# A change to a kernel

A Trainium2 kernel in raw Bass. Each change is traced through the code before it is run; then its result is given, and at the end why.

## The inputs

From the reference program:

~~~python
D_MODEL = 1024
BATCH = 1
SEQ = 128
DEPTH = 2
DEC_BATCH = 1
DEC_SEQ = 256
PAST_LEN = 128
GRID_W = 64
CHUNK = 128
Q_BLOCK = 128
SGU_GROUPS = 4
SGU_WIDTH = 256
MLA_HEADS = 4
MLA_Q_LORA = 256
MLA_KV_LORA = 128
MLA_NOPE = 64
MLA_ROPE = 32
MLA_V = 64
NA_HEADS = 4
NA_HEAD_DIM = 64
NA_WIN_ROWS = 8
NA_WIN_COLS = 16
DIFF_HEADS = 4
DIFF_QK_DIM = 64
DIFF_V_DIM = 2 * DIFF_QK_DIM
N_BRANCHES = 4
PEER_HEADS = 8
PEER_N_KEYS = 128
PEER_N_EXPERTS = PEER_N_KEYS * PEER_N_KEYS
PEER_KEY_DIM = 256
PEER_TOPK = 16
PEER_TOKEN_BLOCK = 128
ROPE_THETA = 10000.0
LN_EPS = 1e-6
NEG_BIG = -1e30
DEEPNORM_ALPHA = (2 * DEPTH) ** 0.25
DEEPNORM_BETA = (8 * DEPTH) ** -0.25
SPLITS = (SGU_WIDTH, SGU_WIDTH,
          MLA_Q_LORA, MLA_KV_LORA, MLA_ROPE,
          NA_HEADS * NA_HEAD_DIM, NA_HEADS * NA_HEAD_DIM, NA_HEADS * NA_HEAD_DIM,
          DIFF_HEADS * 2 * DIFF_QK_DIM, DIFF_HEADS * 2 * DIFF_QK_DIM, DIFF_HEADS * DIFF_V_DIM)
IN_WIDTH = sum(SPLITS)
~~~

The reference program's inputs, by name, type and shape:

~~~text
x_prompt: float32 [1, 128, 1024]
x_sample: float32 [1, 256, 1024]
cache_mla_ckv: float32 [1, 2, 128, 128]
cache_mla_krope: float32 [1, 2, 128, 32]
cache_na_k: float32 [1, 2, 128, 4, 64]
cache_na_v: float32 [1, 2, 128, 4, 64]
cache_diff_k: float32 [1, 2, 128, 4, 128]
cache_diff_v: float32 [1, 2, 128, 4, 128]
c: float32 [1, 1024]
c_ctx: float32 [1024]
w_mod: float32 [2, 1024, 6144]
b_mod: float32 [2, 6144]
w_in: float32 [2, 1024, 3232]
sgu_norm_g: float32 [2, 256]
sgu_w: float32 [2, 4, 128, 128]
sgu_b: float32 [2, 4, 128]
mla_q_norm_g: float32 [2, 256]
mla_w_uq: float32 [2, 256, 384]
mla_kv_norm_g: float32 [2, 128]
mla_w_ukv: float32 [2, 128, 512]
na_rpb: float32 [2, 4, 15, 31]
diff_lambda_q1: float32 [2, 64]
diff_lambda_k1: float32 [2, 64]
diff_lambda_q2: float32 [2, 64]
diff_lambda_k2: float32 [2, 64]
diff_norm_g: float32 [2, 128]
w_branch_a: float32 [2, 256, 1024]
w_branch_b: float32 [2, 256, 1024]
w_branch_c: float32 [2, 256, 1024]
w_branch_d: float32 [2, 512, 1024]
w_gate: float32 [2, 1024, 4096]
b_gate: float32 [2, 4096]
w_out: float32 [2, 1024, 1024]
ln1_g: float32 [2, 1024]
ln1_b: float32 [2, 1024]
peer_w_q: float32 [2, 1024, 2048]
peer_subkeys: float32 [2, 8, 2, 128, 128]
peer_u: float32 [2, 16384, 1024]
peer_v: float32 [2, 16384, 1024]
ln2_g: float32 [2, 1024]
ln2_b: float32 [2, 1024]
~~~

## The kernel

This version passes the check below. Parts that the changes do not touch are left out, as marked.

~~~python
from contextlib import ExitStack
import math
import numpy as np
import concourse.bass as bass
from concourse import mybir
F32 = mybir.dt.float32
I32 = mybir.dt.int32
U32 = mybir.dt.uint32
ALU = mybir.AluOpType
ACT = mybir.ActivationFunctionType
AX = mybir.AxisListType
P = 128
D = 1024
KD = D // P
DEPTH = 2
NT = 3
GRID_W = 64
EPS = 1e-6
ALPHA = (2 * DEPTH) ** 0.25
HEADS = 4
NOPE, ROPE, MV = 64, 32, 64
MQK = NOPE + ROPE
NA_D = 64
DQK, DV = 64, 128
PH, TOPK, NKEYS = 8, 16, 128
NEXP = NKEYS * NKEYS
KSEL = PH * TOPK
NEG_BIG = -1e30
LOWEST = -3.0e38
IN_W = 3232
AU, AV, CQ, CKV, KR, NQ, NK, NV, DQ, DK, DVO = 0, 256, 512, 768, 896, 928, 1184, 1440, 1696, 2208, 2720
C_CKV, C_KR, C_NK, C_NV, C_DK, C_DV, C_W = 0, 128, 160, 416, 672, 1184, 1696
OUT_A, OUT_B, OUT_C, OUT_D = 0, 256, 512, 768
# ... lines 34 to 36 left out
W_SLOT = 1024
W_RING = 6
TT_FIRST = [0, 3, 7, 11]
B_NQ, B_NK, B_DQ, B_DK, TT_BLOCKS = 3, 5, 7, 11, 15
TT_SRC = [[CQ, CQ + 128, CKV], [NQ, NQ + 128, NK, NK + 128],
          [DQ + 128 * i for i in range(4)], [DK + 128 * i for i in range(4)]]
TT_CACHE = {0: [(2, C_CKV)], 1: [(2, C_NK), (3, C_NK + 128)], 3: [(i, C_DK + 128 * i) for i in range(4)]}
BRANCH_K = [2, 2, 2, 4]
HEAD_LAG = 2
P_BUFS = 6
SMALL_UQ, SMALL_KV = 0, 1
S_UKV, S_SW = 0, 512
STAGES = [(0, (0,)), (0, (1, 2)), (1, (0,)), (1, (1, 2))]
LATENT, CONTEXT = (1, 3), (0, 2)
EXPERT_TILES = [(0, 0), (0, 1), (0, 2), (1, 0), (1, 1), (1, 2)]
TILE_NO = {lt: n for n, lt in enumerate(EXPERT_TILES)}
TILES = len(EXPERT_TILES)
ALL_EXPERTS = KSEL * TILES
SMALL = 8
TIGHT = (0, 3)
PAIR = 2
STEP_EXPERTS = [tuple(range(e, e + PAIR)) for e in range(0, ALL_EXPERTS, PAIR)]
ALL_STEPS = len(STEP_EXPERTS)
STEP_OF = {e: g for g, es in enumerate(STEP_EXPERTS) for e in es}
FIRST_STEP = [STEP_OF[KSEL * n] for n in range(TILES)] + [ALL_STEPS]
def done_at(tight, packed):
    out = []
    for g, es in enumerate(STEP_EXPERTS):
        n = es[0] // KSEL
        at = g + (tight if n in TIGHT else packed)
        out.append(max(at, out[-1] + (g == FIRST_STEP[n])) if out else at)
    return out
GELU_AT, WTS_AT, DIAG_AT, SUM_AT = done_at(1, 1), done_at(2, 1), done_at(3, 2), done_at(4, 2)
PLACES = SUM_AT[-1] + 1
def steps_at(when):
    out = [[] for _ in range(PLACES)]
    for p, g in enumerate(when):
        out[g].append(p)
    return out
GELU_IN, WTS_IN, DIAG_IN, SUM_IN = steps_at(GELU_AT), steps_at(WTS_AT), steps_at(DIAG_AT), steps_at(SUM_AT)
V_LAG = 6
U_SMALL, V_SMALL = 4, 7
RINGS = U_SMALL + V_SMALL
MORE = 5
PACKED = RINGS // 2 + MORE
MORE_AT = 13184
def row_slots():
    slot, use, before, uses, last = {}, {}, {}, {}, {}
    for n in range(TILES):
        for k in range(KSEL):
            e = KSEL * n + k
            if n in TIGHT:
                takes = [("u", e, k % U_SMALL, (k % U_SMALL,)), ("v", e, U_SMALL + k % V_SMALL, (U_SMALL + k % V_SMALL,))]
            else:
                c = 2 * ((k + RINGS // 2) % PACKED)
                takes = [("uv", e, RINGS + c // 2, (c, c + 1) if c < RINGS - 1 else (c + 1, c + 2))]
            for what, e, at, cells in takes:
                key = (what, e)
                slot[key] = at
                uses[at] = use[key] = uses.get(at, 0) + 1
                before[key] = [x for i, x in enumerate(last.get(c) for c in cells) if x and x not in [last.get(c) for c in cells[:i]]]
                for c in cells:
                    last[c] = key
    return slot, use, before
ROW_SLOT, ROW_USE, ROW_BEFORE = row_slots()
def rows_of_dot(e):
    return ("u" if e // KSEL in TIGHT else "uv", e)
def rows_of_sum(e):
    return ("v" if e // KSEL in TIGHT else "uv", e)
M_BANKS = 6
HEAD_GROUPS = 4
HG = PH // HEAD_GROUPS
TOPK_PIECES = 15
BEST_PIECE = 11
def spread(ap, axis, n):
    shape = list(ap.shape)
    shape[axis] = n
    return ap.broadcast_to(shape)
def heads_of(m):
    return [(i, kind, h) for kind in "BCD" for i in range(len(STAGES[m][1])) for h in range(HEADS)]
def head_step(m, w):
    heads = heads_of(m)
    scores = [("s", m, w, n) for n in range(2 if heads[w][1] == "D" else 1)] if w < len(heads) else []
    pt = [("pt", m, w - HEAD_LAG)] if 0 <= w - HEAD_LAG < len(heads) else []
    o = [("o", m, w - HEAD_LAG - 1)] if w > HEAD_LAG else []
    return scores, pt + o
def branch_items(m, b):
    ot = [("ot", m, b, k) for k in range(BRANCH_K[b])]
# ... lines 125 to 135 left out
def gates_first(m):
    return [("gate", m, 0, n) for n in range(4)]
def middle_order(m):
    heads = heads_of(m)
    per = len(heads) // 3
    for w in range(len(heads) + HEAD_LAG + 1):
# ... lines 142 to 144 left out
        if i == 0:
# ... lines 146 to 149 left out
            for n, x in enumerate(late):
                share[wait + n * (steps - wait) // len(late)].append(x)
        yield from scores
        yield from share[i]
        yield from rest
def mod_stage(l):
    return CONTEXT[l]
def modt(l, j):
    return ("modt", mod_stage(l), j, l)
def mod_by_vector(l, j):
    return l == 0 and j >= 4
def mod_items(l, parts):
    out, parts = [], list(parts)
    for n, j in enumerate(parts):
        if mod_by_vector(l, j):
            out += [("macc", mod_stage(l), j, k, l) for k in range(2)] + [modt(l, j)]
        else:
            out += [("mod", mod_stage(l), j, l)] + ([modt(l, parts[n - 1])] if n else [])
    return out if mod_by_vector(l, parts[-1]) else out + [modt(l, parts[-1])]
def stage_items(m):
    l, tiles = STAGES[m]
    T = len(tiles)
# ... lines 172 to 204 left out
    def proj(j):
        return [("proj", 1, j, i) for i in range(len(latent))]
# ... lines 207 to 221 left out
WORK = work()
PLACE = {x: n for n, x in enumerate(WORK)}
def cost(x):
    T = len(STAGES[x[1]][1])
    return {"mod": 7, "modt": 1, "macc": 6, "hT": 1, "proj": 7, "norms": 12 * T, "gate": 1.8 * T, "sgu": 1, "tt": 1,
            "mq": 2, "kv": 1, "mqt": 1, "mkt": 1, "s": 1.5, "pt": 1, "o": 1, "ot": 1, "br": 0.6 * T, "outs": 8, "gb": 1.5,
            "mix": 7, "ln1": 9, "h2T": 2, "h2": 1, "pq": 1.8 * T, "ps": 1, "topk": 12 / HEAD_GROUPS}.get(x[0], 0)
def deal(first, last, steps):
    total = sum(cost(x) for x in WORK[first:last])
    out, done, n = [], 0.0, first
    for i in range(len(steps)):
        while n < last and done < total * (i + 1) / len(steps):
            done += cost(WORK[n])
            n += 1
        out.append(n)
    return out
def schedule():
    at = [0] * PLACES
    begin = [PLACE[("begin", m)] for m in range(4)] + [len(WORK)]
    spare, start = 12, 4
    for m in CONTEXT:
        n0 = TILE_NO[(STAGES[m][0], 0)]
        lo = FIRST_STEP[n0]
        body = range(lo + (start if m else 0), FIRST_STEP[n0 + 1])
        first = begin[m + 1] if m else PLACE[("topk", m, 0, 1, 3)]
        for n in range(lo, body.start):
            at[n] = begin[m + 1]
        for n, place in zip(body, deal(first, PLACE[("topk", m + 1, 0, 0, 0)], body)):
            at[n] = place
        first, last = PLACE[("topk", m + 1, 0, 1, 2)], begin[min(m + 3, 4)]
        body = range(FIRST_STEP[n0 + 1], FIRST_STEP[n0 + (3 if m == 0 else 2)] - spare)
        for n, place in zip(body, deal(first, last, body)):
            at[n] = place
        for n in range(body.stop, min(FIRST_STEP[n0 + 3] + start, PLACES)):
            at[n] = last
    assert at == sorted(at)
    return at
def finish_items(n):
    return [("fsum", n)] + [("fg", n, q) for q in range(2)] + [("fin", n)] + [("fl", n, q) for q in range(4)]
FINISH_AT = {SUM_AT[FIRST_STEP[n + 1] - 1]: n for n in range(TILES)}
def program():
    at, g, out = schedule(), 0, []
    for place in range(len(WORK) + 1):
        while g < len(at) and at[g] <= place:
            out.append(("step", g))
            if g in FINISH_AT:
                out += finish_items(FINISH_AT[g])
            g += 1
        out += WORK[place:place + 1]
    return out
PROGRAM = program()
LATENT_SHARE = {"proj": (1, 1), "mix": (1, 1), "pq": (1, 1), "gate": (1, 1), "br": (1, 1), "ps": (1, 1), "h2": (1, 1),
                "s": (2, 3), "pt": (2, 3), "o": (2, 3), "ot": (2, 3), "tt": (2, 3), "kv": (2, 3), "mqt": (2, 3), "mkt": (2, 3)}
def vector_sums():
    at, out = schedule(), []
    for e in range(ALL_EXPERTS):
        k, place = e % KSEL, at[SUM_AT[STEP_OF[e]]]
        x = WORK[place] if place < len(WORK) else ("end", -1)
        n, of = LATENT_SHARE.get(x[0], (0, 1)) if x[1] in LATENT else (0, 1) if x[0] in ("topk", "norms", "ln1") else (1, 4)
        out.append(SMALL <= k and (k + 1) * n // of > k * n // of)
    return out
VECTOR_SUM = vector_sums()
def by_vector(e):
    return VECTOR_SUM[e]
SUM_NO, _sums = [], {True: 0, False: 0}
for _e in range(ALL_EXPERTS):
    SUM_NO.append(_sums[by_vector(_e)])
    _sums[by_vector(_e)] += 1
def sums_before(e, vector):
    return sum(by_vector(i) == vector for i in range(e))
XN_NO, _made = {}, 0
for _x in WORK:
    if _x[0] == "begin":
        for _i in range(len(STAGES[_x[1]][1])):
            _made += 1
            XN_NO["hT", _x[1], _i] = _made
    elif _x[0] == "ln1":
        _made += 1
        XN_NO["h2T", _x[1], _x[2]] = _made
EXPERT_WORK = ("step", "fsum", "fg", "fin", "fl")
FIXED_BY = {"proj": "a", "gate": "a", "sgu": "v", "mq": "v", "kv": "a", "mqt": "v", "mkt": "a", "pt": "a", "ot": "a",
            "gb": "a", "o": "v", "br": "v", "mix": "v", "fg": "a", "fl": "v"}
def evacuator(x):
    kind = x[0]
    if kind in ("hT", "h2T", "h2", "ps"):
        return "av"[x[3] % 2]
    if kind == "pq":
        return "av"[x[2] % 2]
    if kind in ("mod", "modt"):
        return "a" if x[3] else "v"
    if kind == "tt":
        return "v" if x[3] == 0 else "a"
    if kind == "s":
        i, what, h = heads_of(x[1])[x[2]]
        return "v" if what == "C" and x[1] in LATENT else "p"
    return FIXED_BY[kind]
NO_PSUM = ("begin", "macc", "norms", "outs", "ln1_rows", "ln1", "topk", "step", "fsum", "fin")
ITEMS = [x for x in PROGRAM if x[0] not in NO_PSUM]
INDEX = {x: n for n, x in enumerate(ITEMS)}
EVAC_BY = [evacuator(x) for x in ITEMS]
EVAC_COUNT = []
_seen = {"v": 0, "a": 0, "p": 0}
for _w in EVAC_BY:
    _seen[_w] += 1
    EVAC_COUNT.append(_seen[_w])
ROWS = [x[1:] for x in WORK if x[0] == "s"]
ROW_NO = {x: n for n, x in enumerate(ROWS)}
LOCAL = {x: n - ROW_NO[(x[0], 0, 0)] for n, x in enumerate(ROWS)}
D_HEADS = [x for x in ROWS if heads_of(x[0])[x[1]][1] == "D" and x[2] == 0]
C_HEADS = [x for x in ROWS if heads_of(x[0])[x[1]][1] == "C" and x[0] in LATENT]
SLOTS = []
# ... lines 333 to 352 left out
SLOT_OF = {s: n for n, s in enumerate(SLOTS)}
HEAD_SLOTS = W_RING + RINGS * D // W_SLOT
HEAD_LAST = max(n for n, s in enumerate(SLOTS) if s[1] == 0)
# ... lines 356 to 379 left out
        of = BRANCH_K[s[2]] // 2
# ... lines 381 to 386 left out
PACK = ([("mod", j, q) for j in range(12) for q in range(4)] + [("in", j, q) for j in range(7) for q in range(4)]
# ... lines 388 to 390 left out
PACK_OF = {s: n for n, s in enumerate(PACK)}
def slot_width(s):
    if s[0] == "small" and s[2] == SMALL_UQ:
        return 768
    if s[0] == "in":
        return 2 * min(512, IN_W - 512 * s[2])
    return W_SLOT
# ... lines 398 to 403 left out
        def take(n):
            at[0] += n
            return at[0] - n
        def region(o, n):
            assert o + n <= words
            return work[:, o:o + n]
# ... lines 410 to 412 left out
        self.proj = region(po, T * IN_W).rearrange("p (t n) -> p t n", t=T)
# ... lines 414 to 453 left out
        self.ln1 = region(po + D, 2 * D)
# ... lines 455 to 467 left out
M_WORDS = 25952
HEAD_BASE = 10560
def build(nc, a, outs):
    with ExitStack() as ctx:
        def sb(name, words, dt=F32):
            return ctx.enter_context(nc.sbuf_tensor(name, [P, words], dt))
        def sem(name):
            return ctx.enter_context(nc.semaphore(name))
# ... lines 476 to 490 left out
        acc = sb("acc", D)
# ... lines 492 to 494 left out
        wts = sb("wts", SMALL)
        ring = sb("ring", RINGS * D)
        psum = ctx.enter_context(nc.psum_tensor("psum", [P, 8, 512], F32))
        ident = consts[:, K_ID:K_ID + P]
        ones = consts[:, K_ON:K_ON + 1]
        VIEW = [Views(work, M_WORDS, len(tiles), 0 if m else HEAD_BASE) for m, (_, tiles) in enumerate(STAGES)]
        def pair_of_rows(key):
            c = 2 * (ROW_SLOT[key] - RINGS) * D
            return ring[:, c:c + 2 * D] if c + 2 * D <= RINGS * D else work[:, MORE_AT + c - 2 * (RINGS // 2) * D:MORE_AT + c - 2 * (RINGS // 2) * D + 2 * D]
        def row(what, e):
            if e // KSEL in TIGHT:
                c = ROW_SLOT[(what, e)] * D
                return ring[:, c:c + D]
            both = pair_of_rows(("uv", e))
            return both[:, 0:D] if what == "u" else both[:, D:2 * D]
        def weights(n, width):
            p = W_PLACE[n]
            if p < W_RING:
                return wring[:, p * W_SLOT:p * W_SLOT + width]
            return ring[:, (p - W_RING) * W_SLOT:(p - W_RING) * W_SLOT + width]
        def h2_of(t):
            return h2a[:, :] if t == 0 else VIEW[LATENT[0]].h2[:, t - 1, :]
        setup_loaded, silu_done = sem("setup_loaded"), sem("silu_done")
        psum_full, dve_evac, act_evac, probs_ready = sem("psum_full"), sem("dve_evac"), sem("act_evac"), sem("probs_ready")
        w_ready = [sem(f"w_ready{i}") for i in range(HEAD_SLOTS)]
        part_used = sem("part_used")
        rows_in, cache_in, bias_in, ln1_in = (sem(n) for n in ("rows_in", "cache_in", "bias_in", "ln1_in"))
        stored, y_stored = sem("stored"), sem("y_stored")
        dve_step = sem("dve_step")
        macc_ready, xn_ready, norms_ready, new_ready, kb_ready = (
            sem(n) for n in ("macc_ready", "xn_ready", "norms_ready", "new_ready", "kb_ready"))
        cols_ready = sem("cols_ready")
        lam_in, lam_out, sq_in, sq_out, psq_in, psq_out = (sem(n) for n in ("lam_in", "lam_out", "sq_in", "sq_out", "psq_in", "psq_out"))
        negmax_ready, weights_ready = sem("negmax_ready"), sem("weights_ready")
        outs_ready, merge_done, x_ready = sem("outs_ready"), sem("merge_done"), sem("x_ready")
        best_ready, gate_exp, experts_ready = sem("best_ready"), sem("gate_exp"), sem("experts_ready")
        got = [sem(f"got{i}") for i in range(RINGS + PACKED)]
        dots_ready, gelu_ready, wts_ready, diags_made, rows_added, rows_acc = (
            sem(n) for n in ("dots_ready", "gelu_ready", "wts_ready", "diags_made", "rows_added", "rows_acc"))
        sums_ready, sums_free = sem("sums_ready"), sem("sums_free")
        def bank(name):
            return psum[:, INDEX[name] % M_BANKS, :]
        def full(eng, name):
            eng.wait_ge(psum_full, INDEX[name] + 1)
        def evacuated(eng, name):
            n = INDEX[name]
            eng.wait_ge({"v": dve_evac, "a": act_evac, "p": probs_ready}[EVAC_BY[n]], probs_count(name) if EVAC_BY[n] == "p" else EVAC_COUNT[n])
        def probs_count(name):
            return ROW_NO[name[1:]] + 1
        def all_evacuated(eng, names_):
            for who in "va":
                last = [n for n in names_ if EVAC_BY[INDEX[n]] == who]
                if last:
                    evacuated(eng, max(last, key=lambda n: INDEX[n]))
        def key_blocks(m):
            return list(range(VIEW[m].blocks))
        with nc.Block() as block:
            @block.sync
            def _(sp):
                for t in range(NT):
                    src = a["x_prompt"][0] if t == 0 else a["x_sample"][0, (t - 1) * P:t * P, :]
                    sp.dma_start(x[:, t, :], src).then_inc(setup_loaded, 16)
                sp.dma_start(consts[:, :], a["consts"]).then_inc(setup_loaded, 16)
                sp.dma_start(silu, a["cond"]).then_inc(setup_loaded, 16)
                for l in range(DEPTH):
                    sp.dma_start(cols[:, l, :], a["cols"][l]).then_inc(setup_loaded, 16)
                for n, s in enumerate(SLOTS):
                    if W_BEFORE[n] is not None:
                        before = SLOTS[W_BEFORE[n]]
                        if before in PART_NO:
                            sp.wait_ge(part_used, PART_NO[before])
                        elif before[0] == "mod" and mod_by_vector(before[2], before[3]):
                            sp.wait_ge(macc_ready, before[3] - 3)
                        else:
                            full(sp, last_item(before))
                    width = slot_width(s)
                    l, key = (s[2], (s[0],) + s[3:]) if s[0] == "mod" else (STAGES[s[1]][0], (s[0],) + s[2:])
                    sp.dma_start(weights(n, width), a["wpack"][l, PACK_OF[key], :, 0:width]).then_inc(w_ready[W_PLACE[n]], 16)
                for n, (l, t) in enumerate(EXPERT_TILES):
                    if l == DEPTH - 1:
                        sp.wait_ge(x_ready, n + 1)
                        sp.dma_start(outs[0][0] if t == 0 else outs[1][0, (t - 1) * P:t * P, :], x[:, t, :]).then_inc(y_stored, 16)
                sp.wait_ge(y_stored, 16 * NT)
                sp.wait_ge(stored, 16 * 6 * DEPTH)
            @block.tensor
            def _(pe):
                pe.wait_ge(setup_loaded, 16 * 7)
                pe.wait_ge(silu_done, 1)
                def slot(s, k):
                    n = SLOT_OF[s]
                    pe.wait_ge(w_ready[W_PLACE[n]], 16 * W_USE[n])
                    return weights(n, slot_width(s)).rearrange("p (k n) -> p k n", k=k)
                def room(name):
                    if INDEX[name] >= M_BANKS:
                        evacuated(pe, ITEMS[INDEX[name] - M_BANKS])
                    return bank(name)
                def expert_step(g):
                    for e in [e for p in SUM_IN[g] for e in STEP_EXPERTS[p] if not by_vector(e)]:
                        if e % KSEL == 0 and e:
                            pe.wait_ge(sums_free, e // KSEL)
                        pe.wait_ge(got[ROW_SLOT[rows_of_sum(e)]], 16 * ROW_USE[rows_of_sum(e)])
                        pe.wait_ge(diags_made, SUM_NO[e] + 1)
                        for q in range(2):
                            last = nc.tensor.matmul(psum[:, 6 + q, :], wdiag[:, SUM_NO[e] % SMALL, :], row("v", e)[:, 512 * q:512 * (q + 1)],
                                                    start=(e % KSEL == 0), stop=False)
                        last.then_inc(rows_added, 1)
                def expert_work(it):
                    kind, n = it[0:2]
                    if kind == "step":
                        expert_step(n)
                    elif kind == "fsum":
                        pe.wait_ge(rows_acc, sums_before(KSEL * (n + 1), True))
                        for q in range(2):
                            last = nc.tensor.matmul(psum[:, 6 + q, :], ident, acc[:, 512 * q:512 * (q + 1)], start=False, stop=True)
                        last.then_inc(sums_ready, 1)
                    elif kind in ("fg", "fl"):
# ... lines 611 to 616 left out
                        for k in range(4):
                            col = modT[l][:, 40 + 4 * q + k, c:c + 1] if kind == "fg" else cols[:, l, C_L2 + 4 * q + k:C_L2 + 4 * q + k + 1]
                            last = nc.tensor.matmul(out[:, k * P:(k + 1) * P], spread(col, 1, P), ident, start=True, stop=True)
                        last.then_inc(psum_full, 1)
                for it in PROGRAM:
# ... lines 622 to 627 left out
                    T, N = v.T, v.N
# ... lines 629 to 749 left out
                    elif kind == "kv":
# ... lines 751 to 753 left out
                        nc.tensor.matmul(out, v.TT[:, 2, b * P:(b + 1) * P], small[:, S_UKV:S_UKV + 512],
                                         start=True, stop=True).then_inc(psum_full, 1)
                    elif kind == "mqt":
                        i = it[2]
# ... lines 758 to 770 left out
                    elif kind == "s":
# ... lines 772 to 783 left out
                        else:
                            lo = 64 * n
                            q, k = v.TT[lo:lo + 64, B_DQ + h, i * P:(i + 1) * P], v.TT[lo:lo + 64, B_DK + h, 0:nk]
                        nc.tensor.matmul(out[:, 0:nk], q, k, start=True, stop=True).then_inc(psum_full, 1)
                    elif kind == "pt":
                        w = it[2]
# ... lines 790 to 838 left out
                    elif kind == "pq":
                        c = it[2]
                        out = room(it)
                        w = slot(("pq", m, c), KD)
                        for k in range(KD):
                            last = nc.tensor.matmul(out[:, 0:N], w[:, k, :], v.hT[:, k, :], start=(k == 0), stop=(k == KD - 1))
                        last.then_inc(psum_full, 1)
                    elif kind == "ps":
                        i, q = it[2:]
                        out = room(it)
                        sub = slot(("sub", m, q // 2), 8)
                        if (i, q) == (0, 0):
                            all_evacuated(pe, [("pq", m, c) for c in range(16)])
                        for n in range(4):
                            c = 4 * q + n
                            last = nc.tensor.matmul(out[:, n * P:(n + 1) * P], v.qT[:, c, i * P:(i + 1) * P], sub[:, c % 8, :], start=True, stop=True)
                        last.then_inc(psum_full, 1)
            @block.scalar
            def _(act):
                act.wait_ge(setup_loaded, 16 * 7)
                nc.scalar.activation(silu, silu, ACT.Silu).then_inc(silu_done, 1)
                def taken(ins):
                    return ins.then_inc(act_evac, 1)
                sq, psq = [0], [0]
                def square_roots(width, scale):
                    sq[0] += 1
                    act.wait_ge(sq_in, sq[0])
                    nc.scalar.activation(stat[:, 16:16 + width], stat[:, 0:width], ACT.Sqrt,
                                         bias=consts[:, K_EPS:K_EPS + 1], scale=scale).then_inc(sq_out, 1)
                def expert_step(g):
                    for p in GELU_IN[g]:
                        es = STEP_EXPERTS[p]
                        act.wait_ge(dots_ready, es[-1] + 1)
                        s = es[0] % SMALL
                        nc.scalar.activation(acts[:, s:s + len(es)], dots[:, s:s + len(es)], ACT.Gelu).then_inc(gelu_ready, 1)
                    for p in DIAG_IN[g]:
                        act.wait_ge(wts_ready, p + 1)
                        for e in STEP_EXPERTS[p]:
                            if by_vector(e):
                                continue
                            d = SUM_NO[e]
                            if d >= SMALL:
                                act.wait_ge(rows_added, d - SMALL + 1)
                            nc.scalar.activation(wdiag[:, d % SMALL, :], ident, ACT.Identity, scale=wts[:, e % SMALL:e % SMALL + 1])\
                                .then_inc(diags_made, 1)
                def expert_work(it):
                    kind, n = it[0:2]
                    if kind == "step":
                        expert_step(n)
                    elif kind == "fg":
                        q = it[2]
                        if q == 0:
                            act.wait_ge(sums_ready, n + 1)
                        full(act, it)
                        taken(nc.scalar.copy(acc[:, 512 * q:512 * (q + 1)], bank(it)))
                    elif kind == "fin":
                        psq[0] += 1
                        act.wait_ge(psq_in, psq[0])
                        nc.scalar.activation(pstat[:, 1:2], pstat[:, 0:1], ACT.Sqrt, bias=consts[:, K_EPS:K_EPS + 1]).then_inc(psq_out, 1)
                def shift_scale(it, sh, sc):
                    kind, m, i, q = it
                    l, tiles = STAGES[m]
                    c = min(tiles[0], 1)
                    full(act, it)
                    evacuated(act, modt(l, 3 if kind == "hT" else 9))
                    for k in range(4):
                        n = 4 * q + k
                        last = nc.scalar.activation(VIEW[m].hT[:, n, i * P:(i + 1) * P], bank(it)[:, k * P:(k + 1) * P], ACT.Identity,
                                                    bias=modT[l][:, sh + n, c:c + 1], scale=modT[l][:, sc + n, c:c + 1])
                    taken(last)
                for it in PROGRAM:
# ... lines 910 to 915 left out
                    T, N = v.T, v.N
# ... lines 917 to 1018 left out
                    elif kind == "ln1_rows":
                        full(act, ("ot", m, 3, 3))
                        act.dma_start(v.ln1, a["rows"][l:l + 1, R_L1G:R_W].broadcast_to([P, 2 * D])).then_inc(ln1_in, 16)
                    elif kind == "gb":
                        full(act, it)
# ... lines 1024 to 1037 left out
                    elif kind == "topk" and it[4] == BEST_PIECE:
                        t = tiles[it[2]]
                        act.wait_ge(best_ready, HEAD_GROUPS * TILE_NO[(l, t)] + it[3] + 1)
                        gt = gates[:, t * KSEL + it[3] * HG * TOPK:t * KSEL + (it[3] + 1) * HG * TOPK]
                        nc.scalar.activation(gt, gt, ACT.Exp).then_inc(gate_exp, 1)
            @block.vector
            def _(dve):
                dve.wait_ge(setup_loaded, 16 * 7)
                steps = [0]
                def step(ins):
                    steps[0] += 1
                    ins.then_inc(dve_step, 1)
                def sync():
                    dve.wait_ge(dve_step, steps[0])
                def link(ins):
                    step(ins)
                    sync()
                def taken(ins):
                    return ins.then_inc(dve_evac, 1)
                sq, psq = [0], [0]
                def roots(width):
                    sync()
                    sq[0] += 1
                    dve.sem_inc(sq_in, 1)
                    dve.wait_ge(sq_out, sq[0])
                    link(nc.vector.reciprocal(stat[:, 32:32 + width], stat[:, 16:16 + width]))
                bn = stat[:, 160:256]
                def mean_var(slot_, src, width):
                    nb = (width + 511) // 512
                    part = bn[:, 12 * (slot_ % 3):12 * (slot_ % 3) + 6 * nb]
                    for i in range(nb):
                        step(nc.vector.bn_stats(part[:, 6 * i:6 * i + 6], src[:, i * (width // nb):(i + 1) * (width // nb)]))
                    sync()
                    link(nc.vector.bn_aggr(bn[:, 36 + 2 * slot_:38 + 2 * slot_], part))
                    step(nc.vector.tensor_copy(stat[:, slot_:slot_ + 1], bn[:, 37 + 2 * slot_:38 + 2 * slot_]))
                def expert_step(g):
                    for e in [e for p in SUM_IN[g] for e in STEP_EXPERTS[p] if by_vector(e)]:
                        add_row(e)
                    if g < ALL_STEPS:
                        n = STEP_EXPERTS[g][0] // KSEL
                        l, t = EXPERT_TILES[n]
                        if g == FIRST_STEP[n]:
                            m = [n_ for n_, (l_, ts) in enumerate(STAGES) if l_ == l and t in ts][0]
                            evacuated(dve, ("h2", m, STAGES[m][1].index(t), 0))
                            evacuated(dve, ("h2", m, STAGES[m][1].index(t), 1))
                        for e in STEP_EXPERTS[g]:
                            u, key = row("u", e), rows_of_dot(e)
                            dve.wait_ge(got[ROW_SLOT[key]], 16 * ROW_USE[key])
                            nc.vector.tensor_tensor_reduce(u, u, h2_of(t), 1.0, 0.0, ALU.mult, ALU.add,
                                                           dots[:, e % SMALL:e % SMALL + 1]).then_inc(dots_ready, 1)
                    for p in WTS_IN[g]:
                        e, size = STEP_EXPERTS[p][0], len(STEP_EXPERTS[p])
                        s, tk = e % SMALL, EXPERT_TILES[e // KSEL][1] * KSEL + e % KSEL
                        dve.wait_ge(gelu_ready, p + 1)
                        if e >= SMALL:
                            dve.wait_ge(diags_made, sums_before(e - SMALL + size, False))
                        if e >= SMALL and sums_before(e - SMALL + size, True):
                            dve.wait_ge(rows_acc, sums_before(e - SMALL + size, True))
                        nc.vector.tensor_tensor(wts[:, s:s + size], acts[:, s:s + size], gates[:, tk:tk + size], ALU.mult).then_inc(wts_ready, 1)
                def add_row(e):
                    n, w, v_row = e // KSEL, wts[:, e % SMALL:e % SMALL + 1], row("v", e)
                    dve.wait_ge(wts_ready, STEP_OF[e] + 1)
                    dve.wait_ge(got[ROW_SLOT[rows_of_sum(e)]], 16 * ROW_USE[rows_of_sum(e)])
                    if SUM_NO[e] == sums_before(KSEL * n, True):
                        if n:
                            dve.wait_ge(sums_ready, n)
                        ins = nc.vector.tensor_scalar(acc[:, :], v_row, w, None, ALU.mult)
                    else:
                        dve.wait_ge(rows_acc, SUM_NO[e])
                        ins = nc.vector.scalar_tensor_tensor(out=acc[:, :], in0=v_row, scalar=w, in1=acc[:, :], op0=ALU.mult, op1=ALU.add)
                    ins.then_inc(rows_acc, 1)
                def expert_work(it):
                    kind, n = it[0:2]
# ... lines 1111 to 1115 left out
                    if kind == "fg":
# ... lines 1117 to 1119 left out
                        evacuated(dve, it)
                        link(nc.vector.tensor_tensor(psum[:, 6 + q, :], psum[:, 6 + q, :], acc[:, 512 * q:512 * (q + 1)], ALU.mult))
                        xs = x[:, t, 512 * q:512 * (q + 1)]
                        link(nc.vector.scalar_tensor_tensor(out=xs, in0=xs, scalar=ALPHA, in1=psum[:, 6 + q, :], op0=ALU.mult, op1=ALU.add))
                        if q:
                            dve.sem_inc(sums_free, 1)
                    elif kind == "fin":
                        for i in range(2):
# ... lines 1128 to 1148 left out
                def normalised(m, i, k):
                    nc.vector.tensor_scalar(VIEW[m].xn[:, i, :], x[:, STAGES[m][1][i], :], bn[:, 36 + 2 * k:37 + 2 * k], stat[:, 32 + k:33 + k],
                                            ALU.subtract, ALU.mult).then_inc(xn_ready, 1)
                def shift_scale(it, sh, sc):
                    kind, m, i, q = it
                    l, tiles = STAGES[m]
                    c = min(tiles[0], 1)
                    full(dve, it)
                    evacuated(dve, modt(l, 3 if kind == "hT" else 9))
                    for k in range(4):
                        n = 4 + k
                        last = nc.vector.tensor_scalar(VIEW[m].hT[:, n, i * P:(i + 1) * P], bank(it)[:, k * P:(k + 1) * P],
                                                       modT[l][:, sc + n, c:c + 1], modT[l][:, sh + n, c:c + 1], ALU.mult, ALU.add)
                    taken(last)
# ... lines 1163 to 1183 left out
                def rotate(dst, src, t, groups, half, kc, ks, hold):
                    cs = spread(consts[:, kc + (t - 1) * half:kc + t * half].unsqueeze(1), 1, groups)
                    sn = spread(consts[:, ks + (t - 1) * half:ks + t * half].unsqueeze(1), 1, groups)
                    x1, x2 = src[:, :, 0:half], src[:, :, half:2 * half]
                    bufs = [hold[:, i * groups * half:(i + 1) * groups * half].rearrange("p (g n) -> p g n", g=groups) for i in range(4)]
                    for b_, (u, w) in zip(bufs, [(x1, cs), (x2, sn), (x2, cs), (x1, sn)]):
                        step(nc.vector.tensor_tensor(b_, u, w, ALU.mult))
                    sync()
                    step(nc.vector.tensor_tensor(dst[:, :, 0:half], bufs[0], bufs[1], ALU.subtract))
                    return nc.vector.tensor_tensor(dst[:, :, half:2 * half], bufs[2], bufs[3], ALU.add)
                def norms(m):
                    v, (l, tiles) = VIEW[m], STAGES[m]
                    T = v.T
# ... lines 1197 to 1231 left out
                    if m in CONTEXT:
# ... lines 1233 to 1243 left out
                        link(nc.vector.tensor_scalar(rows[:, R_DG:R_DG + P], rows[:, R_DG:R_DG + P], cols[:, l, C_LI + 1:C_LI + 2], None, ALU.mult))
                def ln1(m, i):
                    v, (l, tiles) = VIEW[m], STAGES[m]
                    xt = x[:, tiles[i], :]
                    if i == 0:
                        dve.wait_ge(ln1_in, 16 * (m + 1))
                    mean_var(0, xt, D)
                    roots(1)
                    link(nc.vector.scalar_tensor_tensor(out=xt, in0=xt, scalar=bn[:, 36:37], in1=v.ln1[:, 0:D], op0=ALU.subtract, op1=ALU.mult))
                    link(nc.vector.scalar_tensor_tensor(out=xt, in0=xt, scalar=stat[:, 32:33], in1=v.ln1[:, D:2 * D], op0=ALU.mult, op1=ALU.add))
                    mean_var(0, xt, D)
                    roots(1)
                    normalised(m, i, 0)
# ... lines 1257 to 1276 left out
                def top_experts(m, i, g):
# ... lines 1278 to 1318 left out
                    link(nc.vector.tensor_scalar(selA, selA, cols[:, l, C_LO:C_LO + 1], None, ALU.add))
                    nc.vector.tensor_copy(experts[:, t * KSEL + n0:t * KSEL + n0 + HG * TOPK], selA).then_inc(experts_ready, 1)
                    dve.wait_ge(gate_exp, HEAD_GROUPS * TILE_NO[(l, t)] + g + 1)
                    link(nc.vector.tensor_reduce(stat[:, 0:HG], gt, AX.X, ALU.add))
# ... lines 1323 to 1325 left out
                for l in range(DEPTH):
# ... lines 1327 to 1329 left out
                    c = cols[:, l, C_BG:C_BG + 32]
                    nc.vector.tensor_scalar(c, c, 0.5, None, ALU.mult).then_inc(cols_ready, 1)
                sync()
                choosing = {}
                for it in PROGRAM:
# ... lines 1335 to 1340 left out
                    T, N = v.T, v.N
# ... lines 1342 to 1411 left out
                    elif kind == "s":
# ... lines 1413 to 1418 left out
                        if what == "C" and m in LATENT:
# ... lines 1420 to 1426 left out
                            evacuated(dve, it)
                            nc.vector.tensor_reduce(nm, v.nbs[:, c % 2, :], AX.X, ALU.max, negate=True).then_inc(negmax_ready, 1)
                        else:
                            link(nc.vector.tensor_reduce(nm, bank(it)[:, 0:nk], AX.X, ALU.max, negate=True))
                            nc.vector.tensor_scalar(nm, nm, (MQK if what == "B" else 64) ** -0.5, None, ALU.mult).then_inc(negmax_ready, 1)
                    elif kind == "pt":
                        w = it[2]
# ... lines 1434 to 1440 left out
                        if what == "D":
# ... lines 1442 to 1444 left out
                            nc.vector.scalar_tensor_tensor(out=p1, in0=p1, scalar=stat[:, 112 + r:113 + r], in1=p2,
                                                           op0=ALU.mult, op1=ALU.add).then_inc(weights_ready, 1)
                    elif kind == "o":
                        w = it[2]
# ... lines 1449 to 1474 left out
                    elif kind == "br":
# ... lines 1476 to 1478 left out
                        dst = v.merged[:, n, :] if b == 0 else v.sg[:, n % 4, :]
                        ins = nc.vector.scalar_tensor_tensor(out=dst, in0=v.sg[:, n % 4, :], scalar=1.0, in1=bank(it)[:, 0:N], op0=ALU.add, op1=ALU.mult)
                        taken(ins)
                        if b:
                            evacuated(dve, it)
                            nc.vector.tensor_tensor(v.merged[:, n, :], v.merged[:, n, :], v.sg[:, n % 4, :], ALU.add).then_inc(merge_done, 1)
                    elif kind == "mix":
                        j, i = it[2:]
                        if j == 0 and i == 0:
# ... lines 1488 to 1491 left out
                        xs = x[:, tiles[i], 512 * j:512 * (j + 1)]
                        ins = nc.vector.scalar_tensor_tensor(out=xs, in0=xs, scalar=ALPHA, in1=src, op0=ALU.mult, op1=ALU.add)
                        taken(ins)
                        evacuated(dve, it)
                    elif kind == "ln1":
                        ln1(m, it[2])
                    elif kind == "h2" and it[3] == 1:
                        full(dve, it)
                        taken(nc.vector.tensor_copy(h2_of(tiles[it[2]])[:, 512:1024], bank(it)))
                    elif kind == "pq" and it[2] % 2:
                        full(dve, it)
                        taken(nc.vector.tensor_copy(v.qT[:, it[2], :], bank(it)[:, 0:N]))
                    elif kind == "ps" and it[3] % 2:
                        i, q = it[2:]
                        full(dve, it)
                        taken(nc.vector.tensor_copy(v.S[i][:, 4 * q:4 * q + 4, :], bank(it).rearrange("p (c n) -> p c n", n=P)))
                    elif kind == "topk":
                        if it[4] == 0:
                            choosing[it[1:4]] = top_experts(*it[1:4])
                        next(choosing[it[1:4]])
            @block.gpsimd
            def _(pool):
                pool.wait_ge(setup_loaded, 16 * 7)
                def ask(what, e):
                    key = (what, e)
                    for was, b in ROW_BEFORE[key]:
                        if was == "u":
                            pool.wait_ge(dots_ready, b + 1)
                        else:
                            pool.wait_ge(rows_acc if by_vector(b) else rows_added, SUM_NO[b] + 1)
                    at = EXPERT_TILES[e // KSEL][1] * KSEL + e % KSEL
                    index = bass.IndirectOffsetOnAxis(ap=experts[:, at:at + 1], axis=0)
                    if what == "uv":
                        dst, table = pair_of_rows(key), a["peer_uv"]
                    else:
                        dst, table = row(what, e), a["peer_" + what]
                    pool.indirect_dma_start(dst, None, table, index).then_inc(got[ROW_SLOT[key]], 16)
                for n in range(TILES):
                    for k in range(KSEL):
                        e = KSEL * n + k
                        if k % (HG * TOPK) == 0:
                            pool.wait_ge(experts_ready, e // (HG * TOPK) + 1)
                        if n not in TIGHT:
                            ask("uv", e)
                            continue
                        ask("u", e)
                        if k >= V_LAG:
                            ask("v", e - V_LAG)
                    if n in TIGHT:
                        for e in range(KSEL * (n + 1) - V_LAG, KSEL * (n + 1)):
                            ask("v", e)
_OUTS = [(1, 128, 1024), (1, 256, 1024), (2, 128, 128), (2, 128, 32), (2, 128, 256), (2, 128, 256), (2, 128, 512), (2, 128, 512)]
_SHAPES = [(1, 128, 1024), (1, 256, 1024), (1, 2, 128, 128), (1, 2, 128, 32), (1, 2, 128, 4, 64), (1, 2, 128, 4, 64),
           (1, 2, 128, 4, 128), (1, 2, 128, 4, 128)]
def shape_constants():
    c = np.zeros((P, K_W), np.float32)
    c[:, K_ID:K_ID + P] = np.eye(P)
    c[:, K_ON] = 1
    col = np.arange(GRID_W)
    start = np.clip(col - 8, 0, GRID_W - 16)
    inside = (col[None] >= start[:, None]) & (col[None] < start[:, None] + 16)
    c[:, K_MA:K_MA + 256] = np.tile(np.where(inside, 0.0, NEG_BIG), (2, 4))
    c[:, K_IO:K_IO + 16] = np.arange(16)
    c[:, K_EPS] = EPS
    tok = np.arange(256)
    for half, kc, ks in ((16, K_C16, K_S16), (32, K_C32, K_S32)):
        nf = half // 2
        inv = (np.float32(10000.0) ** (-np.arange(nf, dtype=np.float32) / nf)).astype(np.float32)
        row, cc = (tok // GRID_W).astype(np.float32), (tok % GRID_W).astype(np.float32)
        ang = np.concatenate([row[:, None] * inv, cc[:, None] * inv], 1).astype(np.float32)
        for t in range(2):
            c[:, kc + t * half:kc + (t + 1) * half] = np.cos(ang[t * P:(t + 1) * P])
            c[:, ks + t * half:ks + (t + 1) * half] = np.sin(ang[t * P:(t + 1) * P])
    return c
def pack_weights(v):
    pack = np.zeros((DEPTH, len(PACK), P, W_SLOT), np.float32)
    def put(key, block):
        pack[:, PACK_OF[key], :, 0:block.shape[-1]] = block
    def rows_of(w, col, width, k0, nk):
        block = w[:, k0 * P:(k0 + nk) * P, col:col + width].reshape(DEPTH, nk, P, width)
        return block.transpose(0, 2, 1, 3).reshape(DEPTH, P, nk * width)
    for key in PACK:
        if key[0] in ("mod", "in", "out"):
            w = v[{"mod": "w_mod", "in": "w_in", "out": "w_out"}[key[0]]]
            put(key, rows_of(w, key[1] * 512, min(512, w.shape[2] - key[1] * 512), 2 * key[2], 2))
        elif key[0] == "pq":
            put(key, rows_of(v["peer_w_q"], key[1] * P, P, 0, KD))
        elif key[0] == "gate":
            put(key, rows_of(v["w_gate"], key[1] * D + key[2] * P, P, 0, KD))
# ... lines 1581 to 1617 left out
def kernel(**inputs):
    import concourse.bacc as _bacc
    from concourse.bass_utils import run_bass_kernel_spmd as _run
    nc = _bacc.Bacc("TRN2", target_bir_lowering=False, num_devices=1)
    arrays = {f"in_{n}": w for n, w in layouts({k: np.asarray(w) for k, w in inputs.items()}).items()}
    a = {n[3:]: nc.dram_tensor(n, w.shape, F32, kind="ExternalInput").ap() for n, w in arrays.items()}
    outs = [nc.dram_tensor(f"out_{i}", s, F32, kind="ExternalOutput").ap() for i, s in enumerate(_OUTS)]
    build(nc, a, outs)
    r = _run(nc, [arrays], core_ids=[0])
    return tuple(r.results[0][f"out_{i}"].reshape(s) for i, s in enumerate(_SHAPES))
~~~

## The check

Each version is built for the chip and then run in the instruction-level simulator with its race detector on. The run must end, and the outputs must be finite and agree with the reference within bounds. A version can fail by a data race, a semaphore race, a deadlock, NaN or inf, wrong values, a read of memory that it has not written, or a refusal by the build. The simulator fills memory that was never written with NaN and refuses most reads of bytes that still belong to an earlier tile. The race detector takes semaphore waits and drains, with what follows from them, as order. Queue order serves between TensorE's matmuls and transposes, except in the row-tile case below; on another engine it does not order a compute instruction's write after an earlier compute instruction's read, whatever the distance. It also counts as data races, when nothing orders them, two engines on one PSUM bank and 32-partition quadrant, reads included; two matmuls from different row tiles of one tiling mode into one bank and quadrant; and two Pool instructions in which different Q7 cores both read or both write the same 16 partitions, the cores being counted from each operand's start partition. A wait on an engine's compute instruction covers its earlier compute instructions. Most reads of SBUF or PSUM bytes last written under another tensor's name are refused, padding included.

## Change 1, to the kernel above

~~~diff
--- before.py
+++ after.py
@@ -75,6 +75,7 @@
     return out
 GELU_IN, WTS_IN, DIAG_IN, SUM_IN = steps_at(GELU_AT), steps_at(WTS_AT), steps_at(DIAG_AT), steps_at(SUM_AT)
 V_LAG = 6
+SUM_BEHIND = 9
 U_SMALL, V_SMALL = 4, 7
 RINGS = U_SMALL + V_SMALL
 MORE = 5
@@ -270,25 +271,23 @@
         out += WORK[place:place + 1]
     return out
 PROGRAM = program()
-LATENT_SHARE = {"proj": (1, 1), "mix": (1, 1), "pq": (1, 1), "gate": (1, 1), "br": (1, 1), "ps": (1, 1), "h2": (1, 1),
-                "s": (2, 3), "pt": (2, 3), "o": (2, 3), "ot": (2, 3), "tt": (2, 3), "kv": (2, 3), "mqt": (2, 3), "mkt": (2, 3)}
-def vector_sums():
+def acc_sums():
     at, out = schedule(), []
     for e in range(ALL_EXPERTS):
         k, place = e % KSEL, at[SUM_AT[STEP_OF[e]]]
         x = WORK[place] if place < len(WORK) else ("end", -1)
-        n, of = LATENT_SHARE.get(x[0], (0, 1)) if x[1] in LATENT else (0, 1) if x[0] in ("topk", "norms", "ln1") else (1, 4)
+        n, of = (1, 2) if e // KSEL in TIGHT else (0, 1) if x[0] in ("topk", "norms", "ln1") else (1, 4)
         out.append(SMALL <= k and (k + 1) * n // of > k * n // of)
     return out
-VECTOR_SUM = vector_sums()
-def by_vector(e):
-    return VECTOR_SUM[e]
+ACC_SUM = acc_sums()
+def in_acc(e):
+    return ACC_SUM[e]
 SUM_NO, _sums = [], {True: 0, False: 0}
 for _e in range(ALL_EXPERTS):
-    SUM_NO.append(_sums[by_vector(_e)])
-    _sums[by_vector(_e)] += 1
-def sums_before(e, vector):
-    return sum(by_vector(i) == vector for i in range(e))
+    SUM_NO.append(_sums[in_acc(_e)])
+    _sums[in_acc(_e)] += 1
+def sums_before(e, added):
+    return sum(in_acc(i) == added for i in range(e))
 XN_NO, _made = {}, 0
 for _x in WORK:
     if _x[0] == "begin":
@@ -589,7 +588,7 @@
                         evacuated(pe, ITEMS[INDEX[name] - M_BANKS])
                     return bank(name)
                 def expert_step(g):
-                    for e in [e for p in SUM_IN[g] for e in STEP_EXPERTS[p] if not by_vector(e)]:
+                    for e in [e for p in SUM_IN[g] for e in STEP_EXPERTS[p] if not in_acc(e)]:
                         if e % KSEL == 0 and e:
                             pe.wait_ge(sums_free, e // KSEL)
                         pe.wait_ge(got[ROW_SLOT[rows_of_sum(e)]], 16 * ROW_USE[rows_of_sum(e)])
@@ -874,7 +873,7 @@
                     for p in DIAG_IN[g]:
                         act.wait_ge(wts_ready, p + 1)
                         for e in STEP_EXPERTS[p]:
-                            if by_vector(e):
+                            if in_acc(e):
                                 continue
                             d = SUM_NO[e]
                             if d >= SMALL:
@@ -1071,7 +1070,7 @@
                     link(nc.vector.bn_aggr(bn[:, 36 + 2 * slot_:38 + 2 * slot_], part))
                     step(nc.vector.tensor_copy(stat[:, slot_:slot_ + 1], bn[:, 37 + 2 * slot_:38 + 2 * slot_]))
                 def expert_step(g):
-                    for e in [e for p in SUM_IN[g] for e in STEP_EXPERTS[p] if by_vector(e)]:
+                    for e in [e for p in SUM_IN[g] for e in STEP_EXPERTS[p] if in_acc(e) and e // KSEL not in TIGHT]:
                         add_row(e)
                     if g < ALL_STEPS:
                         n = STEP_EXPERTS[g][0] // KSEL
@@ -1512,13 +1511,31 @@
             @block.gpsimd
             def _(pool):
                 pool.wait_ge(setup_loaded, 16 * 7)
+                sums = [e for e in range(ALL_EXPERTS) if in_acc(e) and e // KSEL in TIGHT]
+                summed = [0]
+                def add_row(e):
+                    n, w, v_row, key = e // KSEL, wts[:, e % SMALL:e % SMALL + 1], row("v", e), rows_of_sum(e)
+                    pool.wait_ge(wts_ready, STEP_OF[e] + 1)
+                    pool.wait_ge(got[ROW_SLOT[key]], 16 * ROW_USE[key])
+                    if SUM_NO[e] == sums_before(KSEL * n, True):
+                        if n:
+                            pool.wait_ge(sums_free, n)
+                        ins = nc.gpsimd.tensor_scalar(acc[:, :], v_row, w, None, ALU.mult)
+                    else:
+                        pool.wait_ge(rows_acc, SUM_NO[e])
+                        ins = nc.gpsimd.scalar_tensor_tensor(out=acc[:, :], in0=v_row, scalar=w, in1=acc[:, :], op0=ALU.mult, op1=ALU.add)
+                    ins.then_inc(rows_acc, 1)
+                def add_rows_before(e):
+                    while summed[0] < len(sums) and sums[summed[0]] < e:
+                        add_row(sums[summed[0]])
+                        summed[0] += 1
                 def ask(what, e):
                     key = (what, e)
                     for was, b in ROW_BEFORE[key]:
                         if was == "u":
                             pool.wait_ge(dots_ready, b + 1)
                         else:
-                            pool.wait_ge(rows_acc if by_vector(b) else rows_added, SUM_NO[b] + 1)
+                            pool.wait_ge(rows_acc if in_acc(b) else rows_added, SUM_NO[b] + 1)
                     at = EXPERT_TILES[e // KSEL][1] * KSEL + e % KSEL
                     index = bass.IndirectOffsetOnAxis(ap=experts[:, at:at + 1], axis=0)
                     if what == "uv":
@@ -1534,12 +1551,15 @@
                         if n not in TIGHT:
                             ask("uv", e)
                             continue
+                        add_rows_before(e - SUM_BEHIND)
                         ask("u", e)
                         if k >= V_LAG:
                             ask("v", e - V_LAG)
                     if n in TIGHT:
                         for e in range(KSEL * (n + 1) - V_LAG, KSEL * (n + 1)):
+                            add_rows_before(e + V_LAG - SUM_BEHIND)
                             ask("v", e)
+                        add_rows_before(KSEL * (n + 1))
 _OUTS = [(1, 128, 1024), (1, 256, 1024), (2, 128, 128), (2, 128, 32), (2, 128, 256), (2, 128, 256), (2, 128, 512), (2, 128, 512)]
 _SHAPES = [(1, 128, 1024), (1, 256, 1024), (1, 2, 128, 128), (1, 2, 128, 32), (1, 2, 128, 4, 64), (1, 2, 128, 4, 64),
            (1, 2, 128, 4, 128), (1, 2, 128, 4, 128)]
~~~

### Trace

**Step 1. The hunks in order.**
- `SUM_BEHIND = 9`: a new lag constant for Pool.
- `vector_sums`/`by_vector` become `acc_sums`/`in_acc`. The share for tiles in `TIGHT` (0 and 3) becomes (1, 2). `SUM_NO` and `sums_before` follow it.
- PE `expert_step` and the ACT diag loop use the renamed filter (banks 6 and 7, `wdiag`, `rows_added`, `diags_made`).
- DVE `expert_step` calls `add_row` only for tiles outside `TIGHT`.
- Pool gains `add_row` (reads `wts`, a `ring` row and `acc`; writes `acc`; waits on `wts_ready`, `got`, `sums_free`, `rows_acc`; increments `rows_acc`) and `add_rows_before`. `ask` uses the renamed filter.
- The Pool main loop calls `add_rows_before(e - SUM_BEHIND)` before `ask("u", e)`, `add_rows_before(e + V_LAG - SUM_BEHIND)` in the tail, and `add_rows_before(KSEL * (n + 1))` at the end of a tight tile.

**Step 2. Which experts are summed in `acc`.** For tile 0, `SMALL <= k and (k + 1) // 2 > k // 2` selects odd k from 9 to 127, which is 60 experts: 9, 11, ..., 125, 127. `SUM_NO` gives them 0 to 59. PE keeps 0 to 7 and the even ones, so expert 0 still starts banks 6 and 7 with `start=True`. The partition of experts between the two sums is complete, because PE, ACT and the adders all test `in_acc`.

**Step 3. Operands on Pool.** `acc`, `ring` and `wts` are all SBUF tensors, so the rule that GpSimd cannot reach PSUM is not touched. The scalar `w` is a `[P, 1]` slice. The Trainium skill does not say whether Pool takes `scalar_tensor_tensor`; nothing printed rules it out. `acc` is first written by `tensor_scalar` when `SUM_NO[e] == 0`, at e = 9, before any read of it in this chain. All operands start at partition 0 and span 128 partitions, so each Q7 core stays on its own 16.

**Step 4. Does Pool overwrite a row or a weight that is still being read?** `ask("v", e)` in tile 0 reuses the slot of `("v", e - 7)`. If that expert is in `acc`, the wait is `rows_acc >= SUM_NO[b] + 1`, which is the completion of Pool's own sum. The `wts` slot of expert 9 (slot 1) is rewritten by the step for 16 and 17, where DVE waits for `rows_acc >= sums_before(16 - 8 + 2, True)`, meaning experts below 10. That is 1, so expert 9's sum has completed. Both reuses are ordered by that semaphore.

**Step 5. Two engines on `rows_acc` and `acc`.** Pool makes increments 1 to 60. DVE's first sum of tile 1 waits for `sums_ready >= 1`, which PE raises after `rows_acc >= sums_before(128, True)` = 60, so the two incrementers would not overlap there. For tile 3 Pool waits for `sums_free >= 3`. DVE increments that after the linked `fg` operation of tile 2 that reads `acc`. A part of `fg` and `fin` is left out, so any other use of `acc` there cannot be judged. The printed handover is ordered.

**Step 6. First trips of Pool.** For e = 0 to 18, `add_rows_before(e - 9)` reaches at most "below 9" and adds nothing. At e = 19 it covers experts below 10 and adds expert 9. It needs `wts_ready >= STEP_OF[9] + 1` = 5. Step 4's weights are made at `WTS_AT[4]` = 6, whose dots are experts 12 and 13. Those `u` rows have already been requested. Row `v` 9 was requested just after `u` 15. The early trips progress.

**Step 7. A middle trip.** At DVE step 30 the dots are experts 60 and 61, and the weights are those of step 28 (experts 56, 57). The slot wait asks for sums of experts below 50. Before asking `u` 61, Pool ran `add_rows_before(52)`, so those sums were already issued. In the other direction, the last one, expert 51, needs the weights of step 25, made at place 27 with dots up to 55; `u` 55 was asked earlier. Question: can the PE sums block Pool's `v` requests? After `u` 61 Pool asks `v` 55, which needs the slot of expert 48, summed by PE at place 28. DVE supplies its weights at place 26, ACT its diag at place 27 with GELU input up to the dots of step 26, and PE then needs only `v` 48, already asked. The steady state has no cycle. The `experts_ready` waits at k = 32, 64 and 96 come before that trip's sums; DVE at step 15 needs sums below 20, and Pool did those below 22 before `u` 31, so k = 32 adds no cycle.

**Step 8. The last trips of tile 0.** After `u` 127 and `v` 121, the tail loop runs e = 122 to 127 with `add_rows_before(e - 3)`. At e = 127 that means experts below 124, so 123 is the last. It needs the weights of step 61, made at place 63, whose dots are experts 126 and 127. Their rows have been asked, so this wait can be met. Pool then asks `v` 127.

Next comes `add_rows_before(KSEL * (n + 1))` = `add_rows_before(128)`. Two experts remain, 125 and 127. Expert 125 lies in step 62, so `pool.wait_ge(wts_ready, STEP_OF[e] + 1)` asks for 63.

**Step 9. Who raises `wts_ready` to 63?** The only increment is DVE's `tensor_tensor(wts...)` in the `WTS_IN[g]` loop. From `done_at(2, 1)`, step 62 belongs to tile 0, which is in `TIGHT`, so `WTS_AT[62]` = 64. Step 63 is at 65. Weight 63 of the counter is therefore produced inside `expert_step(64)`.

Within that call the order on DVE is: the sums, which are none (tile 0 is filtered out); then `for e in STEP_EXPERTS[64]`, that is experts 128 and 129; and only then `for p in WTS_IN[g]`. The dot of 128 waits on `dve.wait_ge(got[ROW_SLOT[key]], 16 * ROW_USE[key])` with key `("uv", 128)`. With `PACKED` = 10, `c = 2 * ((0 + 5) % 10)` = 10 and the slot is 11 + 5 = 16. It is the first use, so the wait is `got[16] >= 16`.

**Step 10. Who raises `got[16]`?** The array is incremented only by `pool.indirect_dma_start(...)` in `ask`. The request for `("uv", 128)` is issued in the trip n = 1, k = 0, which stands behind `add_rows_before(128)` in Pool's instruction stream. Pool waits there on `wts_ready >= 63`, with the counter at 62 after DVE's place 63. Slot 16 has no earlier user that could have supplied the 16.

Could DVE take the weights of step 62 earlier? The wait on `got[16]` precedes them in its own program order, and `PROGRAM` emits step 64 only once. Could another engine fill the gap? ACT and PE raise neither semaphore. The cycle is closed: Pool waits for DVE's weights of experts 124 and 125, and DVE waits for Pool's gather of row 128.

Before the change, the loop over tile 0 ended with `ask("v", 127)` and moved on to `experts_ready` and `ask("uv", 128)`, while DVE or PE did the sums. That freedom is what the final drain removes.

**Step 11. Remaining place, tile 3.** The same shape occurs for experts 509 and 511: the weights of step 254 are at place 256, after the dots of experts 512 and 513. It would lock in the same way, but is never reached.

**Step 12. Weighing.** The accesses to `acc`, `wts` and the rows are ordered by `rows_acc`, `sums_ready` and `sums_free`. The first certain failure is the mutual wait at the border of tiles 0 and 1, independent of timing. A build refusal of the Pool operation is possible but not supported by any printed line. The forecast is a deadlock with Pool at `wts_ready >= 63` and DVE at `got[16] >= 16`.

Verdict before the run: it deadlocks (chance of passing: 3 in 100).

### Result

The version was refused by the build.

~~~text
ValueError: I-21208: Engine Pool is invalid for TensorScalarPtr instruction. Must be DVE. A scalar_tensor_tensor runs only on the Vector engine (DVE), and the compiler refuses the program. Use nc.vector.scalar_tensor_tensor
  line 1511, in build: @block.gpsimd
  line 1554, in _: add_rows_before(e - SUM_BEHIND)
  line 1530, in add_rows_before: add_row(sums[summed[0]])
  line 1526, in add_row: ins = nc.gpsimd.scalar_tensor_tensor(out=acc[:, :], in0=v_row, scalar=w, in1=acc[:, :], op0=ALU.mult, op1=ALU.add)
~~~

## Trying a fix

The message refuses the Pool `scalar_tensor_tensor` at line 1526, reached from the call at line 1554. The change moved the tight tiles' sums there. Expert 9, `SUM_NO` 0, took `nc.gpsimd.tensor_scalar` and was accepted; expert 11 is the first to take the refused branch. To keep them on Pool, the repair here scales and adds in two instructions that Pool takes. Scaling the row in place needs no buffer, but the add must wait for it. Step 10's lock stands behind the refusal: the final drain wants `wts_ready >= 63` before row 128 is asked. Weights 64 need the dots through 131, while row 135 reuses cells 4 and 5, holding v rows 126 and 127. The drain therefore belongs after request 131 and before 135; the same holds after tile 3.

~~~diff
--- before.py
+++ after.py
@@ -531,5 +531,5 @@
         dots_ready, gelu_ready, wts_ready, diags_made, rows_added, rows_acc = (
             sem(n) for n in ("dots_ready", "gelu_ready", "wts_ready", "diags_made", "rows_added", "rows_acc"))
-        sums_ready, sums_free = sem("sums_ready"), sem("sums_free")
+        sums_ready, sums_free, row_scaled = sem("sums_ready"), sem("sums_free"), sem("row_scaled")
         def bank(name):
             return psum[:, INDEX[name] % M_BANKS, :]
@@ -1513,5 +1513,5 @@
                 pool.wait_ge(setup_loaded, 16 * 7)
                 sums = [e for e in range(ALL_EXPERTS) if in_acc(e) and e // KSEL in TIGHT]
-                summed = [0]
+                summed, scaled = [0], [0]
                 def add_row(e):
                     n, w, v_row, key = e // KSEL, wts[:, e % SMALL:e % SMALL + 1], row("v", e), rows_of_sum(e)
@@ -1524,5 +1524,8 @@
                     else:
                         pool.wait_ge(rows_acc, SUM_NO[e])
-                        ins = nc.gpsimd.scalar_tensor_tensor(out=acc[:, :], in0=v_row, scalar=w, in1=acc[:, :], op0=ALU.mult, op1=ALU.add)
+                        nc.gpsimd.tensor_scalar(v_row, v_row, w, None, ALU.mult).then_inc(row_scaled, 1)
+                        scaled[0] += 1
+                        pool.wait_ge(row_scaled, scaled[0])
+                        ins = nc.gpsimd.tensor_tensor(acc[:, :], acc[:, :], v_row, ALU.add)
                     ins.then_inc(rows_acc, 1)
                 def add_rows_before(e):
@@ -1550,4 +1553,6 @@
                             pool.wait_ge(experts_ready, e // (HG * TOPK) + 1)
                         if n not in TIGHT:
+                            if k == V_SMALL and n - 1 in TIGHT:
+                                add_rows_before(KSEL * n)
                             ask("uv", e)
                             continue
@@ -1560,5 +1565,4 @@
                             add_rows_before(e + V_LAG - SUM_BEHIND)
                             ask("v", e)
-                        add_rows_before(KSEL * (n + 1))
 _OUTS = [(1, 128, 1024), (1, 256, 1024), (2, 128, 128), (2, 128, 32), (2, 128, 256), (2, 128, 256), (2, 128, 512), (2, 128, 512)]
 _SHAPES = [(1, 128, 1024), (1, 256, 1024), (1, 2, 128, 128), (1, 2, 128, 32), (1, 2, 128, 4, 64), (1, 2, 128, 4, 64),
~~~

Pool now uses `tensor_scalar` and `tensor_tensor`, with `row_scaled` ordering the in-place product before the add. `rows_acc` then covers the reads of row and weight. The drain before request 135 needs only dots through 131, and it supplies expert 125 before DVE's step 67 wants it. At tile 3, `wts_ready >= 197` follows tile 2's finish on DVE. Remaining risks are a later refusal of a Pool operand and dependences in left-out lines; passing is likely. Chance of passing: 83 in 100.

The patched version passed the check.

The run confirms that the build takes Pool's `tensor_scalar` and `tensor_tensor` and that the simulated run ends with no race; the patched version was not run on a chip. The patch cures the fault and keeps the tight tiles' sums on Pool. It gives up one fused operation for two with a wait between, and the drain at a tile's end. No run tested the moved drain alone, so its need rests on the trace.

## Why change 1 failed

The deciding rule comes from the message: a scalar_tensor_tensor runs only on the Vector engine. Operand shapes and semaphores play no part. Before the change every sum that went to `acc` ran in DVE's `add_row`, all but the first of each tile as `nc.vector.scalar_tensor_tensor`.

The lock behind it follows from program order. A wait placed before a request on Pool cannot depend on work that DVE does only after that request has landed; earlier, Pool asked for row 128 without waiting for the sums of experts 125 and 127.

The trace in hindsight. Step 3 closed the operand check on the absence of a rule, with "nothing printed rules it out". Step 12 then put the refusal below the deadlock, although a refusal comes before any run. The printed code did show that every visible `scalar_tensor_tensor` was on `nc.vector` and that the diff moved it to an engine where no printed line had issued it. That marked it as a risk, though it did not state the rule.

The deadlock of steps 8 to 10 recounts correctly, but the failing version never met it, because no program was built. In step 10, ACT does wait on `wts_ready`, in `act.wait_ge(wts_ready, p + 1)`. It only waits there and never raises the count, so the cycle stands. The patched version takes the drain out of the tile's end and puts it before the request with `k == V_SMALL` in the next tile, so this cycle is gone.

To carry over. When a change moves an instruction to another engine, check first that the builder accepts that instruction there, and leave the question open if no rule is at hand. Here `scalar_tensor_tensor` is accepted only on `nc.vector`, and such a refusal is met before any deadlock found by tracing waits.
